# A change to a kernel

A Trainium2 kernel in raw Bass. Each change is traced through the code before it is run; then its result is given, and at the end why.

## The inputs

From the reference program:

~~~python
D_MODEL = 1024
BATCH = 1
SEQ = 256
DEPTH = 2
HEAD_DIM = 64
LRU_WIDTH = D_MODEL // 2
LRU_BLOCKS = LRU_WIDTH // HEAD_DIM
SB_HEADS = D_MODEL // 256
FOX_HEADS = D_MODEL // 256
SB_WIDTH = SB_HEADS * HEAD_DIM
FOX_WIDTH = FOX_HEADS * HEAD_DIM
D_MIX = LRU_WIDTH + SB_WIDTH + FOX_WIDTH
CONV_WIDTH = 4
LRU_C = 8.0
D_FF = 2816
Q_BLOCK = 128
N_SUB = 3
EPS = 1e-6
SPLIT_SIZES = (LRU_WIDTH, LRU_WIDTH,
               SB_WIDTH, SB_WIDTH, SB_WIDTH,
               FOX_WIDTH, FOX_WIDTH, FOX_WIDTH,
               FOX_HEADS)
N_IN = sum(SPLIT_SIZES)
SPLIT_POINTS = tuple(int(v) for v in np.cumsum(SPLIT_SIZES)[:-1])
CHUNK = 64
NEG_INF = -1e30
N_MIXERS = 4
GROUP_W = D_MODEL // N_MIXERS
D_MIX_2 = N_MIXERS * GROUP_W
POOL_WINDOWS = (2, 4, 8, 16)
N_POOL_GROUPS = len(POOL_WINDOWS)
POOL_GROUP = GROUP_W // N_POOL_GROUPS
CA_HEADS = GROUP_W // HEAD_DIM
CA_LEFT_CHUNKS = 8
CA_MAX_REL = 256
CA_REL_SIZE = CHUNK + CA_MAX_REL
SA_HEADS = GROUP_W // HEAD_DIM
def setup_inputs(seed=0):
    out = dict(first_inputs(seed))
    for name, value in second_inputs(seed + 1).items():
        if name != "x":
            out[name + "_2"] = value
    return out
def setup_inputs(seed=0):
    import zlib
    import numpy as np
    out = dict(_drawn_inputs(seed))
    spreads = {}
    factors = {'b_rgate': 8.0,
     'b_igate': 8.0,
     'g_mix_2': 3.311,
     'pool_scale_2': 4.66,
     'ca_rel_2': 2.877,
     'mla_g_cq_2': 8.0,
     'mla_g_ckv_2': 7.61,
     'g_group_2': 4.321,
     'g_ffn_2': 4.576}
    for name, (base, spread) in spreads.items():
        noise = np.random.default_rng([zlib.crc32(name.encode()), seed]).standard_normal(out[name].shape)
        drawn = base * np.exp(spread * noise) if base else spread * noise
        out[name] = jnp.asarray(drawn.astype(out[name].dtype))
    for name, factor in factors.items():
        out[name] = (out[name] * factor).astype(out[name].dtype)
    return out
~~~

## The kernel

This version passes the check below. Parts that the changes do not touch are left out, as marked.

~~~python
from contextlib import ExitStack
import numpy as np
import concourse.bass as bass
from concourse import mybir
F32 = mybir.dt.float32
F32R = mybir.dt.float32r
ALU = mybir.AluOpType
ACT = mybir.ActivationFunctionType
AX = mybir.AxisListType
D = 1024
S = 256
KD = 8
# ... lines 13 to 23 left out
    at, out = 0, {}
# ... lines 25 to 39 left out
VEC, NVEC = columns(VEC_SPEC)
SUBS = [("ffn", 0, 0), ("mix1", 0, 1), ("ffn", 0, 2), ("ffn", 1, 0), ("mix1", 1, 1), ("ffn", 1, 2),
# ... lines 42 to 55 left out
NADA = 120
FFN_AT = {n: j for j, n in enumerate(n for n in range(NSUB) if SUBS[n][0] == "ffn")}
ATT0 = {1: 0, 4: 2, 6: 4, 8: 10}
TR0 = {1: 0, 4: 3, 6: 6, 8: 15}
# ... lines 60 to 67 stand in the diff
def ada_halves(n, t):
    halves = range(2 * ADA_N[n])
    ticks = NF - 3 if n == NSUB - 1 else NTICK["ffn"] - 3
    return [half_panel(n, q) for q in halves if 3 + q * ticks // len(halves) == t]
def build(nc, A):
    ctx = ExitStack()
    with ctx:
        def sb(name, shape, dtype=F32):
            return ctx.enter_context(nc.sbuf_tensor(name, shape, dtype))
        def sem(name):
            return ctx.enter_context(nc.semaphore(name))
        PS = ctx.enter_context(nc.psum_tensor("PS", [128, 8, 512], F32))
# ... lines 80 to 88 left out
        SQ = sb("SQ", [128, KD, S])
# ... lines 90 to 93 left out
        VC = sb("VC", [128, NVEC])
        MOD = sb("MOD", [128, 240])
        AB = sb("AB", [128, 88])
        SM_ = sb("SMALL", [128, 188])
# ... lines 98 to 104 left out
        s_slot = [sem(f"s_slot{i}") for i in range(NSLOT)]
        s_const, s_const_rest, s_vec, s_xload = sem("s_const"), sem("s_const_rest"), sem("s_vec"), sem("s_xload")
        s_gates, s_mlaw, s_poolw = sem("s_gates"), sem("s_mlaw"), sem("s_poolw")
        s_toe_sa, s_toe_ca, s_out = sem("s_toe_sa"), sem("s_toe_ca"), sem("s_out")
        s_toe_hi, s_toe_lo = sem("s_toe_hi"), sem("s_toe_lo")
        s_hi, s_lo, s_half = sem("s_hi"), sem("s_lo"), sem("s_half")
        s_cload, s_cspread, s_cb, s_mod, s_modh = (sem("s_" + k) for k in ("cload", "cspread", "cb", "mod", "modh"))
        s_astep, s_dstep = sem("s_astep"), sem("s_dstep")
        s_xr, s_xg, s_xgl, s_fss, s_frs, s_fa, s_fd = (sem("s_" + k) for k in ("xr", "xg", "xgl", "fss", "frs", "fa", "fd"))
        s_cc, s_mod0, s_ab0 = (sem("s_" + k) for k in ("cc", "mod0", "ab0"))
        s_xt, s_x0, s_sq, s_ss, s_r = sem("s_xt"), sem("s_x0"), sem("s_sq"), sem("s_ss"), sem("s_r")
        s_xn, s_hh, s_hl = sem("s_xn"), sem("s_hh"), sem("s_hl")
        s_ab, s_yh, s_yl, s_psum, s_free, s_early = (sem("s_" + k) for k in ("ab", "yh", "yl", "psum", "free", "early"))
        s_pstep, s_lamr = sem("s_pstep"), sem("s_lamr")
        s_silu, s_glu, s_ah, s_al = sem("s_silu"), sem("s_glu"), sem("s_ah"), sem("s_al")
        s_op, s_x = sem("s_op"), sem("s_x")
        s_lam, s_lame, s_wfa, s_exact = sem("s_lam"), sem("s_lame"), sem("s_wfa"), sem("s_exact")
        s_prep, s_wfh, s_zero1, s_zero2 = sem("s_prep"), sem("s_wfh"), sem("s_zero1"), sem("s_zero2")
        s_proj = sem("s_proj")
        s_asc, s_amx, s_aex = sem("s_asc"), sem("s_amx"), sem("s_aex")
        s_atr, s_apt, s_apv = sem("s_atr"), sem("s_apt"), sem("s_apv")
        s_gnsq, s_gnsum, s_gnss, s_gnr = sem("s_gnsq"), sem("s_gnsum"), sem("s_gnss"), sem("s_gnr")
        s_gny, s_gnh, s_gnl = sem("s_gny"), sem("s_gnh"), sem("s_gnl")
        s_u, s_gate, s_gelusq, s_gelup, s_gelu, s_sig, s_lrut, s_lrue = (sem("s_" + k) for k in (
            "u", "gate", "gelusq", "gelup", "gelu", "sig", "lrut", "lrue"))
        s_om, s_mult, s_ylru = sem("s_om"), sem("s_mult"), sem("s_ylru")
        s_wf, s_fabs, s_fln, s_F = sem("s_wf"), sem("s_fabs"), sem("s_fln"), sem("s_F")
        s_fxsq, s_fxss, s_fxr, s_fox = sem("s_fxsq"), sem("s_fxss"), sem("s_fxr"), sem("s_fox")
        s_z, s_zl, s_zs, s_zh, s_zr, s_cum, s_ze, s_spv, s_fsel = (sem("s_" + k) for k in (
            "z", "zl", "zs", "zh", "zr", "cum", "ze", "spv", "fsel"))
        s_tk, s_relu, s_wsum, s_sel = sem("s_tk"), sem("s_relu"), sem("s_wsum"), sem("s_sel")
        s_savt, s_sav, s_krp, s_gcq, s_msq, s_mss, s_mr, s_rq, s_mn, s_rope, s_qkr = (sem("s_" + k) for k in (
            "savt", "sav", "krp", "gcq", "msq", "mss", "mr", "rq", "mn", "rope", "qkr"))
        s_mq, s_mk, s_mv, s_mkv, s_mlamask = (sem("s_" + k) for k in ("mq", "mk", "mv", "mkv", "mlamask"))
# ... lines 139 to 144 stand in the diff
        def vec(name, i=0, n=1):
            return VC[:, VEC[name] + i:VEC[name] + i + n]
        ident, ones, bd, partner, causal = (const(n) for n in (
            "ident", "ones", "bd", "partner", "causal"))
        eps = const("eps")
        ident1 = identr[:, :].bitcast(F32)
        one = const("one")
        chunk_of = (const("chunk")[:, 128:256], const("chunk")[:, 0:256])
        def v3(ap, a):
            return ap.rearrange("p (a s) -> p a s", a=a)
# ... lines 155 to 217 left out
        SBV = v3(scr(512), 2)
        FXV = v3(scr(512), 2)
        PT = v3(scr(1536), 3)
        SBL = [v3(scr(768), 2) for _ in range(2)]
        Scratch.at = max(Scratch.at, 2 * NF * S + 1536)
# ... lines 223 to 239 left out
        Scratch.at = SCR_N - 512
        JK = scr(256)
        Scratch.at = 0
        scr(4096)
        YH = nc.alloc_sbuf_tensor_at("YH", [128, KD, S], F32R, offset=scr_at)
        YL = nc.alloc_sbuf_tensor_at("YL", [128, KD, S], F32R, offset=scr_at + 4 * KD * S)
# ... lines 246 to 270 left out
        Scratch.at = max(Scratch.at, 2 * NF * S + 1536)
# ... lines 272 to 283 left out
        OT = [SQ[:, 4 + i, :] for i in range(4)]
        XG = v3(SCR[:, 13000:15048], KD)
        OUT = SCR[:, 15200:17248].rearrange("p (t d) -> p t d", t=2)
        stat = [SM_[:, 32 + 16 * i:48 + 16 * i] for i in range(4)]
# ... lines 288 to 294 left out
        def softmax_of(t):
            return v3(P_SM[t], 4)
# ... lines 297 to 312 left out
        def ends_in(n, u):
            kt = depth_of(n)
# ... lines 315 to 328 left out
        def out_banks(n, r):
            return (((0, 1, 2, 3), (4, 5, 0, 1)) if SUBS[n][0] == "mix1" else ((0, 1), (2, 3, 0, 1)))[r]
        def out_bank2(n, r, c):
# ... lines 332 to 345 stand in the diff
            e.dma_start(VC[:, :], A["vecs"]).then_inc(s_vec, 16)
            e.dma_start(CN[:, FIRST:], A["consts"][:, FIRST:]).then_inc(s_const, 16)
            crow = A["crow"]
# ... lines 349 to 378 left out
        def _(e):
# ... lines 380 to 383 left out
            def table_rest(k, low, table, high):
                for h in range(4):
                    e.wait_ge(s_toe_hi, 4 * k + h + 1)
                    e.tensor_tensor(low[:, h, :], table[:, h, :], high[:, h, :].bitcast(F32), ALU.subtract).then_inc(s_toe_lo, 1)
# ... lines 388 to 392 left out
            def square_sums(m):
                for c in range(1, KD if m < NSUB else KD - 1):
# ... lines 395 to 397 left out
                    e.tensor_tensor(SQ[:, c, :], SQ[:, c - 1, :], SQ[:, c, :], ALU.add).then_inc(s_psum, 1)
            def softplus():
                z, x, s_, q_, p_ = SM_[:, 128:136], SM_[:, 136:144], SM_[:, 164:172], SM_[:, 172:180], SM_[:, 180:188]
                count = 0
                def step(ins):
                    nonlocal count
                    count += 1
                    ins.then_inc(s_pstep, 1)
                    e.wait_ge(s_pstep, count)
# ... lines 407 to 424 left out
            def forget_rests():
                for l in range(2):
                    e.wait_ge(s_wfa, l + 1)
                    e.tensor_tensor(WF[:, l, 32:64], vec(f"wf{l}", 0, 32), WF[:, l, 0:32].bitcast(F32), ALU.subtract).then_inc(s_wfh, 1)
            def wide_pools(n):
                l, cnt = SUBS[n][1], v3(const("cnt"), 2)
                count = 5 * l
                def step(ins):
                    nonlocal count
                    count += 1
                    ins.then_inc(s_pwide, 1)
                    e.wait_ge(s_pwide, count)
                e.wait_ge(s_zero2, 6)
                e.wait_ge(s_proj, PROJ0[n] + 7)
# ... lines 439 to 446 left out
                e.tensor_tensor(U2[:, 1, :], U2[:, 1, :], PU[:, 1, 16:272], ALU.subtract).then_inc(s_pmixg, 1)
            cleared = [(buf, 0.0) for buf in (QH, KH, SAK, PU, TSA)] + [(TCA, -BIG)]
            def remainders(n):
                j = FFN_AT[n]
                for f in range(NF):
                    e.wait_ge(s_ah, NF * j + f + 1)
                    e.tensor_tensor(AL[:, f, :], G6[:, 3 + f % 3, :], AH[:, f, :].bitcast(F32), ALU.subtract).then_inc(s_al, 1)
# ... lines 454 to 458 left out
            for n, (kind, l, _) in enumerate(SUBS):
                if n > 0:
                    e.wait_ge(s_xn, 8 * n + 1)
                if kind == "ffn":
                    remainders(n)
                if kind == "mix1":
# ... lines 465 to 470 stand in the diff
                    row = A[f"pscale{l}"]
                    e.dma_start(PSR, bass.AP(tensor=row.tensor, offset=row.offset, ap=[[0, 128], [1, 256]])).then_inc(s_poolw, 16)
                    wide_pools(n)
# ... lines 474 to 481 left out
                if n == 7:
                    e.wait_ge(s_asc, ATT0[6] + 6)
# ... lines 484 to 489 left out
        def _(e):
            def mm(out, lhsT, rhs, start=True, stop=True, skip=False):
                return e.matmul(out, lhsT, rhs, start=start, stop=stop, skip_group_check=skip)
# ... lines 493 to 629 left out
            def columns(n, u, b, freed, between=None):
                if freed:
                    e.wait_ge(s_proj, PROJ0[n] + freed)
# ... lines 633 to 636 left out
            def tokens(n, u, b, freed, between):
                e.wait_ge(s_proj, PROJ0[n] + freed)
# ... lines 639 to 655 left out
            def turned_out(n, o):
                e.wait_ge(s_od, o + 1)
                if tile_ahead(n, o) >= 0:
                    e.wait_ge(s_ol, tile_ahead(n, o) + 1)
                for c in range(2):
                    last = e.transpose(PS[:, turn_bank(n, o), 256 + 128 * c:384 + 128 * c], OT[o % 4][:, 128 * c:128 * c + 128], ident1)
                last.then_inc(s_ot, 1)
            def out_round(n, r, between):
                ks, hr = ROUNDS[SUBS[n][0]][r], down_half(n) + r * len(ROUNDS[SUBS[n][0]][0])
                m8 = 8 * MIX_AT[n]
                for c in range(KD):
# ... lines 667 to 673 left out
                    if r == 0 and c == (6 if SUBS[n][0] == "mix1" else 7):
                        narrow(out, YH[:, ks[0], :])
                    for j, k in enumerate(ks):
                        i = len(ks) * c + j
                        h = hr + i // 8
                        wh, wl = (v3(w, KD) for w in half_of(h))
                        if i % 8 == 0:
# ... lines 681 to 686 stand in the diff
                        mm(out, wh[:, i % 8, :], YL[:, k, :], start=False, stop=False)
                        if i % 8 == 0:
                            e.wait_ge(s_lo, h + 1)
                        last = mm(out, wl[:, i % 8, :], YH[:, k, :], start=False, stop=j == len(ks) - 1)
# ... lines 691 to 707 left out
            def out_proj(n, xh, xl, ready):
                kt = depth_of(n)
# ... lines 710 to 740 left out
            def ffn(n):
# ... lines 742 to 745 left out
                for f in range(BEGIN // 2 if n == 0 else 0, NF):
                    if f >= 5:
                        e.wait_ge(s_glu, NF * j + f - 4)
                    for part in range(2):
# ... lines 750 to 752 left out
                        elif n > 0 and f < 2:
                            early(n, 2 * f + part, 2 + 2 * f + part)
                        else:
                            cols(2 * (UNIT0[n] + f) + part, n, PS[:, up_bank(f), 256 * part:256 * part + 256],
                                 n > 0 and f == 2 and part == 0, part == 0 and f in paced)
# ... lines 758 to 764 stand in the diff
                        e.wait_ge(s_proj, p0 + 2)
                    e.wait_ge(s_u, 4 * l + i + 1)
                    w = SW1.rearrange("p (g i n) -> p g i n", g=2, i=4)
# ... lines 768 to 783 left out
                def fox_score(t):
                    s3 = score_bank(n, (2, 4)[t], t)
                    per = 4 // (t + 1)
                    for h in range(0, 4, per):
                        mm(s3[:, h:h + per, 128 * t:128 * t + 128], identr[:, :],
                           causalr[:, :].rearrange("p (o k) -> p o k", o=1).to_broadcast([128, per, 128]), start=True, stop=False, skip=True)
                    for h in range(4):
# ... lines 791 to 815 stand in the diff
                        rows = slice(64 * j, 64 * j + 64)
                        mm(PS[:, 2 + 2 * p + j, 0:256], SBK[rows, p, 0:128], SBQ[rows, p, :], start=True, stop=False, skip=True)
                    for j in range(2):
                        rows = slice(64 * j, 64 * j + 64)
                        mm(PS[:, 2 + 2 * p + j, 256:384], SBK[rows, p, 128:256], SBQ[rows, p, 128:256],
                           start=False, stop=False, skip=True).then_inc(s_z, 1)
                def stick_sums(p):
                    e.wait_ge(s_zr, 2 * l + p + 1)
                    for h in (2 * p, 2 * p + 1):
                        c = PS[:, 2 + h, 0:384]
                        for part in (SBH[p], SBR[p]):
                            mm(c, ntrir[:, :], part[:, h % 2, :], start=False, stop=False, skip=True)
                        for part in (SBH[p], SBR[p]):
                            mm(c[:, 128:256], nonesr[:, :], part[:, h % 2, 256:384], start=False, stop=False, skip=True)
                        last = mm(v3(c, 3)[:, 0:3:2, :], identr[:, :],
# ... lines 831 to 852 stand in the diff
                columns(n, 2, 0, 0)
                columns(n, 3, 1, 0, lambda: (gate(0), gate(1), forget(range(4))))
                columns(n, 4, 0, 3, lambda: (gate(2), gate(3), forget(range(4, KD))))
# ... lines 856 to 862 left out
                e.wait_ge(s_sig, 4 * l + 4)
                fox_score(0)
                fox_score(1)
# ... lines 866 to 882 stand in the diff
                l = SUBS[n][1]
                h0 = 2 * UNIT0[n]
                a0, r0, p0, o0 = ATT0[n], TR0[n], PROJ0[n], OUT0[n]
                def latent(u, b, freed):
                    e.wait_ge(s_proj, p0 + freed)
# ... lines 888 to 931 left out
                def latent_sums():
# ... lines 933 to 936 left out
                    mm(PS[:, 6, 0:256], ones, MSQ[:, 2, :]).then_inc(s_mss, 1)
# ... lines 938 to 947 left out
                def scores_free(a):
                    if a > a0:
                        e.wait_ge(s_aex, a)
# ... lines 951 to 1107 left out
        def _(e):
            count = {"step": 0, "half": 0}
            def step(ins):
                count["step"] += 1
                ins.then_inc(s_astep, 1)
                e.wait_ge(s_astep, count["step"])
            def lnexp():
                e.preload_act_table_set(LNEXP)
            def hi_half(i):
                u = i // 2
                if u >= len(units):
                    return
                w = units[u][1]
                e.wait_ge(*landed(("half", i, 0)))
                if i >= EXTRA:
                    e.wait_ge(s_half, (i % NSPLIT if i < EXTRA + NSPLIT else i - NSPLIT) + 1)
                e.activation(half_of(i)[0], slot_of(("half", i, 0))[:, 0:w], ACT.Copy).then_inc(s_hi, 1)
            def hi(u):
                hi_half(2 * u)
                hi_half(2 * u + 1)
# ... lines 1128 to 1150 left out
            def renewed(n, c):
# ... lines 1152 to 1162 left out
                if n + 1 == NSUB and c < KD - 1:
                    e.activation(XG[:, c, :], X[:, c, :], ACT.Copy, scale=vec("gfinal", c)).then_inc(s_xg, 1)
            def down(n):
                for u in range(NTICK[SUBS[n][0]])[-depth_of(n) // 2:]:
# ... lines 1167 to 1170 left out
                    if n == 5 and u in (NF + 2, NF + 3):
                        e.wait_ge(s_toe_sa, 32)
                        for h in (0, 1) if u == NF + 2 else (2, 3):
                            e.activation(TSH[:, h, :], TSA[:, h, :], ACT.Copy).then_inc(s_toe_hi, 1)
                    if n in (5, 7) and u in (NF + 4, NF + 5):
                        e.wait_ge(s_toe_ca, 32 if n == 5 else 64)
                        for h in (0, 1) if u == NF + 4 else (2, 3):
                            e.activation(TCH[:, h, :], TCA[:, h, :], ACT.Copy).then_inc(s_toe_hi, 1)
            def ffn(n):
                j = FFN_AT[n]
                def rounded(f):
                    e.wait_ge(s_glu, NF * j + f + 1)
                    e.activation(AH[:, f, :], G6[:, 3 + f % 3, :], ACT.Copy).then_inc(s_ah, 1)
# ... lines 1184 to 1215 left out
                for f in range(2 if n > 0 else 6, NF):
# ... lines 1217 to 1223 left out
                    if n == 0 and f == 16:
                        e.wait_ge(s_const_rest, 16)
                        for exact, k in ((identr, "ident"), (causalr, "causal"), (sbposr, "sbpos"), (revr, "rev"), (ntrir, "ntri"), (nonesr, "nones")):
                            e.activation(exact[:, :], const(k), ACT.Copy).then_inc(s_exact, 1)
# ... lines 1228 to 1242 left out
            def tile_scale(n, o):
                ss, rs = SM_[:, 112 + o % 2:113 + o % 2], SM_[:, 114 + o % 2:115 + o % 2]
                e.wait_ge(s_o, o + 1)
                step(e.activation(JK, OT[o % 4], ACT.Square, accum_out=ss))
                step(e.activation(ss, ss, ACT.Ln, bias=eps, scale=1.0 / 256))
                e.activation(rs, ss, ACT.Exp, scale=-0.5).then_inc(s_oss, 1)
            def tile_out(n, o):
                at, t = OTILES[SUBS[n][0]][o - OUT0[n]]
                e.wait_ge(s_ot, o + 1)
                for c in range(2):
                    last = e.activation(YH[:, at + c, 128 * t:128 * t + 128], PS[:, turn_bank(n, o), 256 + 128 * c:384 + 128 * c], ACT.Copy,
                                        scale=vec(gains_of(n), at + c))
                last.then_inc(s_oh, 1)
# ... lines 1256 to 1262 stand in the diff
                def gate_out(i):
                    e.wait_ge(s_gate, 4 * l + i + 1)
                    for g in range(2):
                        bias = VEC[f"br{l}"] + 4 * g + i
                        last = e.activation(G[:, i, g, :], PS[:, 2 + i, 256 * g:256 * g + 256], ACT.Sigmoid,
                                            bias=VC[:, bias:bias + 1], scale=1.0)
                    last.then_inc(s_sig, 1)
                def stick_logs(p):
# ... lines 1271 to 1274 left out
                    e.activation(l_, l_, ACT.Ln, bias=one, scale=1.0).then_inc(s_zl, 1)
                def stick_high(p):
                    e.wait_ge(s_zs, 2 * l + p + 1)
                    e.activation(SBH[p][:, :, :], SBS[p], ACT.Copy).then_inc(s_zh, 1)
                def stick_weights(p):
                    e.wait_ge(s_cum, 2 * l + p + 1)
                    e.activation(SBL[p], PS[:, 2 + 2 * p:4 + 2 * p, 0:384], ACT.Exp).then_inc(s_ze, 1)
                def exponents(t):
                    p3, s3, st = softmax_of(t), score_bank(n, (2, 4)[t], t), stat[t]
                    e.wait_ge(s_amx, a0 + t + 1)
                    for h in range(4):
                        last = e.activation(p3[:, h, :], s3[:, h, :], ACT.Exp, bias=st[:, h:h + 1], scale=1.0,
                                            accum_out=st[:, 8 + h:9 + h])
                    last.then_inc(s_aex, 1)
# ... lines 1289 to 1294 stand in the diff
                shifted(n, 0, LX[:, 0:2, 3:259])
                hi_half(2 * u0 + 5)
                hi_half(2 * u0 + 6)
                shifted(n, 1, LX[:, 2:4, 3:259])
                hi_half(2 * u0 + 7)
# ... lines 1300 to 1306 left out
                e.wait_ge(s_proj, p0 + 4)
                e.activation(GT, LG, ACT.Square).then_inc(s_gelusq, 1)
# ... lines 1309 to 1325 left out
                e.activation(F1, F1, ACT.Ln, bias=one[0:4, :], scale=1.0).then_inc(s_fln, 1)
                projected(5, FXR[:, 2:4, :], 1)
                sq = v3(FSQ, 4)
                e.wait_ge(s_proj, p0 + 6)
                e.activation(sq, FXR, ACT.Square).then_inc(s_fxsq, 1)
# ... lines 1331 to 1333 left out
                e.activation(TT, TT, ACT.Exp, scale=0.5).then_inc(s_mult, 1)
                e.wait_ge(s_fxss, l + 1)
                for b in range(2):
                    half = sq[:, 2 * b:2 * b + 2, :]
                    step(e.activation(half, pair(6 + b), ACT.Ln, bias=eps, scale=1.0 / 64))
                    e.activation(half, half, ACT.Exp, scale=-0.5).then_inc(s_fxr, 1)
                projected(6, SBQ, 0, 0.125)
                hi(u0 + 8)
                hi(u0 + 9)
                e.wait_ge(s_half, h0 + 16)
                e.activation(SBK, pair(1), ACT.Copy).then_inc(s_proj, 1)
# ... lines 1345 to 1355 stand in the diff
                step(e.activation(GT[:, 0, :], PS[:, 7, 0:256], ACT.Ln, bias=eps, scale=1.0 / 512))
                e.activation(GT[:, 0, :], GT[:, 0, :], ACT.Exp, scale=-0.5).then_inc(s_gnr, 1)
                by_keys(2)
                stick_logs(1)
                for k in range(4):
                    e.wait_ge(s_gny, 4 * l + k + 1)
                    e.activation(YH[:, k, :], LG[:, k, :], ACT.Copy).then_inc(s_gnh, 1)
# ... lines 1363 to 1380 stand in the diff
                    if c in (2, 3):
                        hi_half(2 * u0 + 26 + c)
                hi_half(2 * u0 + 30)
            def mixer2(n):
                l = SUBS[n][1]
                u0, h0 = UNIT0[n], 2 * UNIT0[n]
                a0, r0, p0, o0 = ATT0[n], TR0[n], PROJ0[n], OUT0[n]
                def landed_in(u):
                    e.wait_ge(s_half, h0 + 2 * u + 2)
                def projected(u, out, b, scale=1.0):
                    landed_in(u)
                    e.activation(out, pair(b), ACT.Copy, scale=scale).then_inc(s_proj, 1)
# ... lines 1393 to 1403 left out
                def exponents2(a, t, scale, turns):
                    p3, s3, s4, st = softmax2_of(a, t), score_bank(n, 2, t), score_pair(2, t), stat[a % 2]
                    at = 4 if a < a0 + 2 else 0
                    e.wait_ge(s_amx, a + 1)
                    e.wait_ge(s_atr, turns)
# ... lines 1409 to 1412 left out
                    last.then_inc(s_aex, 1)
                def by_keys(r, kt, tiles):
                    e.wait_ge(s_atr, r + 1)
                    e.wait_ge(s_apv, tiles)
                    e.activation(PT2[:, kt, :], PS[:, 4 + r % 2, :], ACT.Copy).then_inc(s_apt, 1)
# ... lines 1418 to 1430 left out
                e.activation(SAK[64:128, :], PS[0:64, 0, 0:256], ACT.Copy).then_inc(s_proj, 1)
# ... lines 1432 to 1436 left out
                e.activation(MSQ[:, 0:2, :], pair(1), ACT.Square).then_inc(s_proj, 1)
# ... lines 1438 to 1440 left out
                e.activation(IW, v3(PS[:, 7, 0:256], 2)[:, :, 64:72], ACT.Copy, scale=float(8 ** -0.5 * 64 ** -0.5)).then_inc(s_sav, 1)
                hi(u0 + 5)
                landed_in(4)
                e.activation(MSQ[:, 2, :], PS[:, 0, 0:256], ACT.Square).then_inc(s_msq, 1)
                e.activation(CKV, PS[:, 0, 0:256], ACT.Copy).then_inc(s_proj, 1)
# ... lines 1446 to 1454 left out
                e.activation(rq, rq, ACT.Exp, scale=-0.5).then_inc(s_rq, 1)
                e.activation(MSQ[:, 3, :], MSQ[:, 3, :], ACT.Exp, scale=-0.5).then_inc(s_mr, 1)
# ... lines 1457 to 1460 left out
                e.activation(MV, pair(7), ACT.Copy).then_inc(s_mkv, 1)
# ... lines 1462 to 1591 left out
        def _(e):
            count = {"step": 0}
            def step(ins):
                count["step"] += 1
                ins.then_inc(s_dstep, 1)
                e.wait_ge(s_dstep, count["step"])
            def ts(out, a, s1, s2, op0, op1):
                return e.tensor_scalar(out, a, s1, s2, op0) if s2 is None else e.tensor_scalar(out, a, s1, s2, op0, op1)
            def tt(out, a, b, op):
                return e.tensor_tensor(out, a, b, op)
            def stt(out, a, s, b, op0, op1):
                return e.scalar_tensor_tensor(out=out, in0=a, scalar=s, in1=b, op0=op0, op1=op1)
            def lo_half(i):
                u = i // 2
                if u >= len(units):
                    return
                w = units[u][1]
                wh, wl = half_of(i)
                e.wait_ge(s_hi, i + 1)
                tt(wl, slot_of(("half", i, 0))[:, 0:w], wh.bitcast(F32), ALU.subtract).then_inc(s_lo, 1)
# ... lines 1612 to 1614 left out
            def ada_half(i, j):
# ... lines 1616 to 1618 left out
                bias = vec(f"bada{i // 36}", 2 * (i % 36) + j) if i < 72 else vec(f"bmod{(i - 72) // 24}", 2 * ((i - 72) % 24) + j)
# ... lines 1620 to 1623 left out
            def share(n, q):
                if q < 2 * ADA_N[n]:
                    ada_half(*half_panel(n, q))
# ... lines 1627 to 1671 left out
            def down(n):
# ... lines 1673 to 1675 left out
                for t in range(first, NTICK[kind]):
                    if t > NF:
                        lo(UNIT0[n] + t + 1)
                    for c in ends_in(n, t - first):
                        residual(n, c)
                        if n == NSUB - 1 and c == KD - 1:
                            e.wait_ge(s_x, 8 * NSUB)
                            ts(XG[:, c, :], X[:, c, :], vec("gfinal", c), None, ALU.mult, None).then_inc(s_xgl, 1)
# ... lines 1684 to 1733 left out
            def unit_rows(n, o):
                e.wait_ge(s_oss, o + 1)
                ts(OT[o % 4], OT[o % 4], SM_[:, 114 + o % 2:115 + o % 2], None, ALU.mult, None).then_inc(s_od, 1)
            def tile_rest(n, o):
                at, t = OTILES[SUBS[n][0]][o - OUT0[n]]
                q = slice(128 * t, 128 * t + 128)
                e.wait_ge(s_oh, o + 1)
                for c in range(2):
                    last = stt(YL[:, at + c, q], PS[:, turn_bank(n, o), 256 + 128 * c:384 + 128 * c], vec(gains_of(n), at + c),
                               YH[:, at + c, q].bitcast(F32), ALU.mult, ALU.subtract)
                last.then_inc(s_ol, 1)
            def partial(n, c):
                e.wait_ge(*summed2(n, 0, c))
                stt(X[:, c, :], out_bank2(n, 0, c), MOD[:, 24 * n + 16 + c:24 * n + 17 + c], X[:, c, :], ALU.mult,
                    ALU.add).then_inc(s_xp, 1)
            def renewal(n):
# ... lines 1750 to 1752 left out
                for c in range(KD):
                    e.wait_ge(*summed2(n, 1, c))
                    stt(X[:, c, :], out_bank2(n, 1, c), MOD[:, 24 * n + 16 + c:24 * n + 17 + c], X[:, c, :], ALU.mult,
                        ALU.add).then_inc(s_x, 1)
# ... lines 1757 to 1765 left out
                if SUBS[n][0] == "mix1":
                    lo_half(2 * u0 + 28)
                lo_half(2 * u0 + 29)
# ... lines 1769 to 1775 stand in the diff
                    e.wait_ge(s_proj, p0 + i // 2 + 1)
                    step(ts(U[:, i, :], LX[:, i, 3:259], VC[:, cw + 12 + i:cw + 13 + i], VC[:, cbv + i:cbv + i + 1],
                            ALU.mult, ALU.add))
                    for j in (2, 1):
                        step(stt(U[:, i, :], LX[:, i, j:j + 256], VC[:, cw + 4 * j + i:cw + 4 * j + i + 1], U[:, i, :],
                                 ALU.mult, ALU.add))
                    stt(U[:, i, :], LX[:, i, 0:256], VC[:, cw + i:cw + i + 1], U[:, i, :], ALU.mult, ALU.add).then_inc(s_u, 1)
                def head_norms():
                    sq = v3(FSQ, 4)
                    for dst, c, g in ((FQ, 0, SM_[:, 156 + l:157 + l]), (FK, 2, vec(f"gqk{l}", 1))):
                        e.wait_ge(s_fxr, 2 * l + 1 + c // 2)
                        for par in range(2):
                            a = slice(64 * par, 64 * par + 64)
                            last = stt(dst[0:64, par:4:2, :], FXR[a, c:c + 2, :], g[a, :], sq[a, c:c + 2, :], ALU.mult, ALU.mult)
                    last.then_inc(s_fox, 1)
# ... lines 1791 to 1806 stand in the diff
                    step(stt(s_, PS[:, 2 + 2 * p:4 + 2 * p, 0:384], 0.0, SBL[p], ALU.max, ALU.add))
                    for h in range(2):
                        diag = v3(s_[:, h, :], 3)[:, 0:3:2, :]
                        last = tt(diag, diag, const("sb01").rearrange("p (o k) -> p o k", o=1).to_broadcast([128, 2, 128]), ALU.mult)
                    last.then_inc(s_zs, 1)
                def stick_rest(p):
                    e.wait_ge(s_zh, 2 * l + p + 1)
                    tt(SBR[p][:, :, :], SBS[p], SBH[p][:, :, :].bitcast(F32), ALU.subtract).then_inc(s_zr, 1)
# ... lines 1815 to 1831 left out
                tt(GT, GT, LG, ALU.mult).then_inc(s_gelup, 1)
# ... lines 1833 to 1838 left out
                stt(F1, F0, -1.0, F0, ALU.mult, ALU.max).then_inc(s_fabs, 1)
# ... lines 1840 to 1843 left out
                stt(TT, q, 1.0, TT, ALU.add, ALU.mult).then_inc(s_om, 1)
# ... lines 1845 to 1851 left out
                lo(u0 + 7)
                head_norms()
                lo(u0 + 8)
                maxima(0)
# ... lines 1856 to 1863 stand in the diff
                e.wait_ge(s_gelu, l + 1)
                tt(LG, U, GT, ALU.mult).then_inc(s_ylru, 1)
                stick_softplus(0)
                e.wait_ge(s_gnsq, l + 1)
                step(tt(GT[:, 0:2, :], GT[:, 0:2, :], GT[:, 2:4, :], ALU.add))
                tt(GT[:, 0, :], GT[:, 0, :], GT[:, 1, :], ALU.add).then_inc(s_gnsum, 1)
                lo(u0 + 10)
                stick_rest(0)
# ... lines 1872 to 1909 stand in the diff
                renewal(n)
            def mixer2(n):
                l = SUBS[n][1]
                u0 = UNIT0[n]
                a0, r0, p0, o0 = ATT0[n], TR0[n], PROJ0[n], OUT0[n]
# ... lines 1915 to 1935 left out
                def selected(t):
# ... lines 1937 to 1939 left out
                    ts(WKR[t][:, :], wk, BIG, -BIG, ALU.mult, ALU.add).then_inc(s_sel, 1)
                def key_turn():
                    cos, sin = const("cos"), const("sin")
                    k1, k2 = ROT[64:96, 0:256], ROT[64:96, 256:512]
                    e.wait_ge(s_proj, p0 + 3)
# ... lines 1945 to 1947 left out
                    tt(KH[64:96, :, :], k1.rearrange("p (o s) -> p o s", o=1).to_broadcast([32, 4, 256]),
                       k2.rearrange("p (o s) -> p o s", o=1).to_broadcast([32, 4, 256]), ALU.add).then_inc(s_qkr, 1)
# ... lines 1950 to 1959 left out
                def latent_norm():
                    e.wait_ge(s_mr, l + 1)
                    stt(CKV, CKV, vec(f"gckv{l}"), MSQ[:, 3, :], ALU.mult, ALU.mult).then_inc(s_mn, 1)
                def maxima2(a, t, scaled=False):
                    st = stat[a % 2]
# ... lines 1965 to 1977 left out
                def inverses(a):
                    st = stat[a % 2]
                    e.wait_ge(s_aex, a + 1)
# ... lines 1981 to 1984 left out
                def values_out(a, o):
                    st = stat[a % 2]
                    e.wait_ge(s_apv, a + 1)
                    tile_free(o)
                    tt(v3(OT[o % 4], 4), v3(PS[:, 6, 0:256], 4),
                       st[:, 12:16].rearrange("p (h o) -> p h o", o=1).to_broadcast([128, 4, 64]), ALU.mult).then_inc(s_o, 1)
                def pooled(t, o):
                    e.wait_ge(s_poolmm, 2 * l + t + 1)
                    tile_free(o)
                    tt(OT[o % 4], PS[:, 6, 0:256], PSR, ALU.mult).then_inc(s_o, 1)
                def narrow_pools():
                    cnt = v3(const("cnt"), 2)
                    e.wait_ge(s_zero2, 6)
                    e.wait_ge(s_proj, p0 + 7)
# ... lines 1999 to 2261 left out
        part, at = {}, 0
# ... lines 2263 to 2311 left out
~~~

## The check

Each version is built for the chip and then run in the instruction-level simulator with its race detector on. The run must end, and the outputs must be finite and agree with the reference within bounds. A version can fail by a data race, a semaphore race, a deadlock, NaN or inf, wrong values, a read of memory that it has not written, or a refusal by the build. The simulator fills memory that was never written with NaN and refuses most reads of bytes that still belong to an earlier tile.

## Change 1, to the kernel above

~~~diff
--- before.py
+++ after.py
@@ -60,8 +60,9 @@
 MIX_AT = {1: 0, 4: 1, 6: 2, 8: 3}
 PROJ0 = {1: 0, 4: 10, 6: 20, 8: 30}
 ROUNDS = {"mix1": ((0, 1, 2, 3), (6, 7, 4, 5)), "mix2": ((6, 7, 0, 1), (4, 5, 2, 3))}
-OTILES = {"mix1": ((6, 0), (6, 1), (4, 0), (4, 1)), "mix2": ((6, 0), (0, 0), (6, 1), (0, 1), (4, 0), (4, 1), (2, 0), (2, 1))}
-OUT0 = {1: 0, 4: 4, 6: 8, 8: 16}
+OTILES = {"mix2": ((6, 0), (0, 0), (6, 1), (0, 1), (4, 0), (4, 1), (2, 0), (2, 1))}
+BRANCH_AT = (6, 4)
+OUT0 = {6: 0, 8: 8}
 SHARE_AT = {"mix1": (21, 21, 21, 23), "mix2": (21, 22, 23, 23)}
 def half_panel(n, q):
     return FIRST_ADA + sum(ADA_N[:n]) + q // 2, q % 2
@@ -139,6 +140,8 @@
         s_pmix, s_pmixg, s_pwide, s_poolmm = sem("s_pmix"), sem("s_pmixg"), sem("s_pwide"), sem("s_poolmm")
         s_o, s_oss, s_od, s_ot, s_oh, s_ol = (sem("s_" + k) for k in ("o", "oss", "od", "ot", "oh", "ol"))
         s_op2, s_xp = sem("s_op2"), sem("s_xp")
+        s_pn, s_inv = sem("s_pn"), sem("s_inv")
+        s_bsq, s_badd, s_bss, s_br, s_by, s_bh, s_bl = (sem("s_" + k) for k in ("bsq", "badd", "bss", "br", "by", "bh", "bl"))
         def const(name, n=None, rows=128):
             n = n or dict(CONST_SPEC)[name]
             return CN[0:rows, CONST[name]:CONST[name] + n]
@@ -332,14 +335,20 @@
             banks = out_banks(n, r)
             return PS[:, banks[c % len(banks)], 0:256]
         def turn_bank(n, o):
-            o -= OUT0[n]
-            return 6 + o % 2 if SUBS[n][0] == "mix1" else (7, 7, 7, 7, 7, 7, 4, 5)[o]
+            return (7, 7, 7, 7, 7, 7, 4, 5)[o - OUT0[n]]
         def tile_ahead(n, o):
             return max([b for b in range(OUT0[n], o) if turn_bank(n, b) == turn_bank(n, o)], default=-1)
         def up_bank(f):
             return 2 + f if f < 2 else (7, 0, 1, 2, 3)[(f - 2) % 5]
         def gains_of(n):
             return f"gmix{SUBS[n][1]}" if SUBS[n][0] == "mix1" else f"ggroup{SUBS[n][1]}"
+        def branch_out(i):
+            return v3(PS[:, 6 + i, :], 2)
+        def branch_sums(i):
+            return PS[:, 7 - i, 0:256]
+        squares, root = SQ[:, 2:4, :], SQ[:, 3, :]
+        def branch_unit(i):
+            return SQ[:, 4 + 2 * i:6 + 2 * i, :]
         block = ctx.enter_context(nc.Block())
         @block.sync
         def _(e):
@@ -465,6 +474,10 @@
                     e.dma_start(SW1[:, :], A[f"gates{l}"]).then_inc(s_gates, 16)
                     e.wait_ge(s_lrut, l + 1)
                     e.tensor_tensor(GT, GT, LG, ALU.mult).then_inc(s_gelu, 1)
+                    for t in range(2):
+                        e.wait_ge(s_inv, 2 * l + t + 1)
+                        inverse = stat[t][:, 12:16].rearrange("p (h o) -> p h o", o=1).to_broadcast([128, 4, 128 * (t + 1)])
+                        e.tensor_tensor(softmax_of(t), softmax_of(t), inverse, ALU.mult).then_inc(s_pn, 1)
                 if kind == "mix2":
                     e.dma_start(SW2[:, 0:1536], A[f"mla{l}"]).then_inc(s_mlaw, 16)
                     e.dma_start(SW2[:, 1536:1792], A[f"poolw{l}"]).then_inc(s_poolw, 16)
@@ -681,6 +694,8 @@
                             e.wait_ge(s_hi, h + 1)
                         if c == 0 and SUBS[n][0] == "mix1" and k < 4:
                             e.wait_ge(s_gnl, 4 * SUBS[n][1] + k + 1)
+                        elif c == 0 and SUBS[n][0] == "mix1":
+                            e.wait_ge(s_bl, 2 * SUBS[n][1] + BRANCH_AT.index(k - k % 2) + 1)
                         elif c == 0:
                             e.wait_ge(s_ol, tile_ready(n, k))
                         mm(out, wh[:, i % 8, :], YH[:, k, :], start=j == 0, stop=False)
@@ -758,7 +773,7 @@
                 out_proj(n, lambda k: AH[:, k, :], lambda k: AL[:, k, :], lambda k: e.wait_ge(s_al, NF * j + k + 1))
             def mixer1(n):
                 l = SUBS[n][1]
-                a0, r0, p0, o0 = ATT0[n], TR0[n], PROJ0[n], OUT0[n]
+                a0, r0, p0 = ATT0[n], TR0[n], PROJ0[n]
                 def gate(i):
                     if i == 0:
                         e.wait_ge(s_gates, 16 * (l + 1))
@@ -791,25 +806,33 @@
                         last = mm(s3[:, h, :], FQ[0:100, h, 128 * t:128 * t + 128], FK[0:100, h, 0:128 * (t + 1)],
                                   start=False, stop=True, skip=True)
                     last.then_inc(s_asc, 1)
-                def fox_turn(t):
-                    e.wait_ge(s_aex, a0 + t + 1)
-                    for kt in range(t + 1):
-                        r = t + kt
-                        if r == 2:
-                            e.wait_ge(s_apt, r0 + 1)
-                        for h in range(4):
-                            last = e.transpose(PS[:, 6 + r % 2, 128 * h:128 * h + 128], softmax_of(t)[:, h, 128 * kt:128 * kt + 128], ident1)
-                        last.then_inc(s_atr, 1)
+                def fox_turn(t, kt):
+                    e.wait_ge(s_pn, 2 * l + t + 1)
+                    r = t + kt
+                    if r == 2:
+                        e.wait_ge(s_apt, r0 + 1)
+                    for h in range(4):
+                        last = e.transpose(PS[:, 6 + r % 2, 128 * h:128 * h + 128], softmax_of(t)[:, h, 128 * kt:128 * kt + 128], ident1)
+                    last.then_inc(s_atr, 1)
+                def by_channels(i, p, values, early_keys, late_keys):
+                    out = branch_out(i)[:, p, :]
+                    for j in range(2):
+                        mm(v3(out[64 * j:64 * j + 64, :], 2), values(0, 2 * p + j), early_keys(j), start=True, stop=False, skip=True)
+                    for j in range(2):
+                        last = mm(out[64 * j:64 * j + 64, 128:256], values(1, 2 * p + j), late_keys(j), start=False, stop=True, skip=True)
+                    return last
                 def fox_values():
                     e.wait_ge(s_apt, r0 + 3)
                     e.wait_ge(s_proj, p0 + 9)
                     e.wait_ge(s_gnr, l + 1)
-                    for t in range(2):
-                        for h in range(4):
-                            for kt in range(t + 1):
-                                last = mm(PS[:, 6 + t, 64 * h:64 * h + 64], PT[:, t + kt, 128 * h:128 * h + 128],
-                                          FXV[:, kt, 64 * h:64 * h + 64], start=kt == 0, stop=kt == t)
+                    for p in range(2):
+                        last = by_channels(0, p, lambda kt, h: FXV[:, kt, 64 * h:64 * h + 64],
+                                           lambda j: PT[:, 0:2, 256 * p + 128 * j:256 * p + 128 * j + 128],
+                                           lambda j: PT[:, 2, 256 * p + 128 * j:256 * p + 128 * j + 128])
                         last.then_inc(s_apv, 1)
+                def branch_squares(i):
+                    e.wait_ge(s_badd, 2 * l + i + 1)
+                    mm(branch_sums(i), ones, squares[:, 0, :]).then_inc(s_bss, 1)
                 def stick_scores(p):
                     e.wait_ge(s_aex, a0 + p + 1)
                     for j in range(2):
@@ -831,22 +854,23 @@
                                   sbposr[:, :].rearrange("p (o k) -> p o k", o=1).to_broadcast([128, 2, 128]),
                                   start=False, stop=True, skip=True)
                     last.then_inc(s_cum, 1)
-                def stick_values(t):
+                def stick_values():
                     e.wait_ge(s_ze, 2 * l + 2)
                     e.wait_ge(s_proj, p0 + 10)
-                    for h in range(4):
-                        for kt in range(t + 1):
-                            q = 128 * (t + kt)
-                            last = mm(PS[:, 4 + t, 64 * h:64 * h + 64], SBL[h // 2][:, h % 2, q:q + 128], SBV[:, kt, 64 * h:64 * h + 64],
-                                      start=kt == 0, stop=kt == t)
+                    e.wait_ge(s_br, 2 * l + 1)
+                    for p in range(2):
+                        last = by_channels(1, p, lambda kt, h: SBV[:, kt, 64 * h:64 * h + 64],
+                                           lambda j: v3(SBL[p][:, j, 0:256], 2), lambda j: SBL[p][:, j, 256:384])
                     last.then_inc(s_spv, 1)
                 def recurrence_sums():
                     e.wait_ge(s_apt, r0 + 2)
                     e.wait_ge(s_gnsum, l + 1)
                     mm(PS[:, 7, 0:256], ones, GT[:, 0, :]).then_inc(s_gnss, 1)
                 def beside_sbv():
-                    fox_turn(1)
+                    fox_turn(0, 0)
+                    fox_turn(1, 0)
                     stick_scores(1)
+                    fox_turn(1, 1)
                     recurrence_sums()
                 for p in range(4):
                     early(n, p, 2 + p)
@@ -866,17 +890,15 @@
                 def beside_fxv():
                     e.wait_ge(s_proj, p0 + 8)
                     stick_scores(0)
-                    fox_turn(0)
                 tokens(n, 8, 0, 7, beside_fxv)
                 tokens(n, 9, 1, 8, beside_sbv)
                 stick_sums(0)
                 fox_values()
                 out_round(n, 0, {
                     0: (lambda: e.wait_ge(s_proj, p0 + 10),),
-                    1: (lambda: stick_sums(1), lambda: turned_out(n, o0), lambda: turned_out(n, o0 + 1), lambda: e.wait_ge(s_ze, 2 * l + 1)),
-                    2: (lambda: stick_values(0), lambda: stick_values(1)),
-                    5: (lambda: turned_out(n, o0 + 2), lambda: turned_out(n, o0 + 3)),
-                    7: (lambda: e.wait_ge(s_o, o0 + 4),),
+                    1: (lambda: stick_sums(1), lambda: branch_squares(0), lambda: e.wait_ge(s_ze, 2 * l + 1)),
+                    2: (stick_values,),
+                    4: (lambda: branch_squares(1),),
                 })
                 out_round(n, 1, {})
             def mixer2(n):
@@ -1256,7 +1278,7 @@
             def mixer1(n):
                 l = SUBS[n][1]
                 u0, h0 = UNIT0[n], 2 * UNIT0[n]
-                a0, r0, p0, o0 = ATT0[n], TR0[n], PROJ0[n], OUT0[n]
+                a0, r0, p0 = ATT0[n], TR0[n], PROJ0[n]
                 def projected(u, out, b, scale=1.0):
                     e.wait_ge(s_half, h0 + 2 * u + 2)
                     e.activation(out, pair(b), ACT.Copy, scale=scale).then_inc(s_proj, 1)
@@ -1289,6 +1311,17 @@
                 def by_keys(r):
                     e.wait_ge(s_atr, r0 + r + 1)
                     e.activation(PT[:, r, :], PS[:, 6 + r % 2, :], ACT.Copy).then_inc(s_apt, 1)
+                def branch_squared(i):
+                    e.wait_ge(*((s_spv, l + 1) if i else (s_apv, a0 + 2)))
+                    e.activation(squares, branch_out(i), ACT.Square).then_inc(s_bsq, 1)
+                def branch_root(i):
+                    e.wait_ge(s_bss, 2 * l + i + 1)
+                    step(e.activation(root, branch_sums(i), ACT.Ln, bias=eps, scale=1.0 / 256))
+                    e.activation(root, root, ACT.Exp, scale=-0.5).then_inc(s_br, 1)
+                def branch_high(i):
+                    e.wait_ge(s_by, 2 * l + i + 1)
+                    at = BRANCH_AT[i]
+                    e.activation(YH[:, at:at + 2, :], branch_unit(i), ACT.Copy).then_inc(s_bh, 1)
                 F1 = FT[0:4, 1, :]
                 hi_half(2 * u0 + 4)
                 normalised(n)
@@ -1345,11 +1378,11 @@
                 exponents(0)
                 exponents(1)
                 stick_logs(0)
-                by_keys(0)
                 projected(8, FXV, 0)
                 e.wait_ge(s_ylru, l + 1)
                 e.activation(GT, LG, ACT.Square).then_inc(s_gnsq, 1)
                 hi(u0 + 10)
+                by_keys(0)
                 by_keys(1)
                 stick_high(0)
                 e.wait_ge(s_gnss, l + 1)
@@ -1363,18 +1396,17 @@
                 stick_weights(0)
                 projected(9, SBV, 1)
                 stick_high(1)
-                tile_scale(n, o0)
-                tile_scale(n, o0 + 1)
+                branch_squared(0)
                 stick_weights(1)
-                hi(u0 + 11)
-                tile_out(n, o0)
-                tile_out(n, o0 + 1)
-                tile_scale(n, o0 + 2)
-                tile_scale(n, o0 + 3)
+                branch_root(0)
+                hi_half(2 * u0 + 22)
+                branch_high(0)
+                branch_squared(1)
+                hi_half(2 * u0 + 23)
+                branch_root(1)
                 hi_half(2 * u0 + 24)
-                tile_out(n, o0 + 2)
+                branch_high(1)
                 hi_half(2 * u0 + 25)
-                tile_out(n, o0 + 3)
                 hi(u0 + 13)
                 for c in range(KD):
                     renewed(n, c)
@@ -1769,7 +1801,7 @@
             def mixer1(n):
                 l = SUBS[n][1]
                 u0 = UNIT0[n]
-                a0, r0, p0, o0 = ATT0[n], TR0[n], PROJ0[n], OUT0[n]
+                a0, p0 = ATT0[n], PROJ0[n]
                 cw, cbv = VEC[f"convw{l}"], VEC[f"convb{l}"]
                 F0, F1 = FT[0:4, 0, :], FT[0:4, 1, :]
                 def conv(i):
@@ -1791,16 +1823,22 @@
                 def maxima(t):
                     e.wait_ge(s_asc, a0 + t + 1)
                     e.tensor_reduce(stat[t][:, 0:4], score_bank(n, (2, 4)[t], t), AX.X, ALU.max, negate=True).then_inc(s_amx, 1)
-                def fox_tile(t):
+                def inverse(t):
                     st = stat[t]
                     e.wait_ge(s_aex, a0 + t + 1)
-                    step(e.reciprocal(st[:, 12:16], st[:, 8:12]))
-                    e.wait_ge(s_apv, a0 + t + 1)
-                    tt(v3(OT[t], 4), v3(PS[:, 6 + t, 0:256], 4),
-                       st[:, 12:16].rearrange("p (h o) -> p h o", o=1).to_broadcast([128, 4, 64]), ALU.mult).then_inc(s_o, 1)
-                def stick_tile(t):
-                    e.wait_ge(s_spv, 2 * l + t + 1)
-                    e.tensor_copy(OT[2 + t], PS[:, 4 + t, 0:256]).then_inc(s_o, 1)
+                    e.reciprocal(st[:, 12:16], st[:, 8:12]).then_inc(s_inv, 1)
+                def branch_sum(i):
+                    e.wait_ge(s_bsq, 2 * l + i + 1)
+                    tt(squares[:, 0, :], squares[:, 0, :], squares[:, 1, :], ALU.add).then_inc(s_badd, 1)
+                def branch_units(i):
+                    e.wait_ge(s_br, 2 * l + i + 1)
+                    for c in range(2):
+                        last = stt(branch_unit(i)[:, c, :], branch_out(i)[:, c, :], vec(gains_of(n), BRANCH_AT[i] + c), root, ALU.mult, ALU.mult)
+                    last.then_inc(s_by, 1)
+                def branch_rest(i):
+                    e.wait_ge(s_bh, 2 * l + i + 1)
+                    at = BRANCH_AT[i]
+                    tt(YL[:, at:at + 2, :], branch_unit(i), YH[:, at:at + 2, :].bitcast(F32), ALU.subtract).then_inc(s_bl, 1)
                 def stick_softplus(p):
                     s_ = SBS[p]
                     e.wait_ge(s_zl, 2 * l + p + 1)
@@ -1856,8 +1894,10 @@
                 lo_half(2 * u0 + 18)
                 maxima(1)
                 lo_half(2 * u0 + 19)
+                inverse(0)
                 e.wait_ge(s_mult, l + 1)
                 step(tt(TT, TT, U, ALU.mult))
+                inverse(1)
                 for i in range(3):
                     e.tensor_tensor_scan(U[:, i, :], AA[:, i, :], TT[:, i, :], 0.0, ALU.mult, ALU.add)
                 step(e.tensor_tensor_scan(U[:, 3, :], AA[:, 3, :], TT[:, 3, :], 0.0, ALU.mult, ALU.add))
@@ -1872,38 +1912,32 @@
                 e.wait_ge(s_gnr, l + 1)
                 for k in range(4):
                     stt(LG[:, k, :], LG[:, k, :], vec(f"gmix{l}", k), GT[:, 0, :], ALU.mult, ALU.mult).then_inc(s_gny, 1)
-                share(n, 0)
                 stick_softplus(1)
                 for k in range(4):
                     e.wait_ge(s_gnh, 4 * l + k + 1)
                     tt(YL[:, k, :], LG[:, k, :], YH[:, k, :].bitcast(F32), ALU.subtract).then_inc(s_gnl, 1)
-                fox_tile(0)
-                fox_tile(1)
                 stick_rest(1)
-                unit_rows(n, o0)
-                unit_rows(n, o0 + 1)
+                branch_sum(0)
+                share(n, 0)
                 share(n, 1)
                 share(n, 2)
-                lo_half(2 * u0 + 22)
                 gates(n)
                 partial(n, 0)
+                branch_units(0)
+                lo_half(2 * u0 + 22)
                 partial(n, 1)
+                branch_sum(1)
+                branch_rest(0)
                 lo_half(2 * u0 + 23)
-                stick_tile(0)
-                stick_tile(1)
                 partial(n, 2)
-                tile_rest(n, o0)
-                tile_rest(n, o0 + 1)
-                unit_rows(n, o0 + 2)
-                unit_rows(n, o0 + 3)
+                partial(n, 3)
+                branch_units(1)
+                lo_half(2 * u0 + 24)
+                branch_rest(1)
+                partial(n, 4)
+                lo_half(2 * u0 + 25)
                 share(n, 3)
-                partial(n, 3)
-                lo_half(2 * u0 + 24)
-                partial(n, 4)
-                tile_rest(n, o0 + 2)
                 partial(n, 5)
-                tile_rest(n, o0 + 3)
-                lo_half(2 * u0 + 25)
                 partial(n, 6)
                 partial(n, 7)
                 gains(n + 1)
~~~

### Trace

1. Hunks in order.
 - Tables: `OTILES` loses mix1, `BRANCH_AT = (6, 4)`, `OUT0 = {6: 0, 8: 8}`.
 - New semaphores: s_pn, s_inv, s_bsq to s_bl.
 - Helpers: `branch_out(i)` is bank 6+i, `branch_sums(i)` is bank 7-i, squares SQ[2:4], root SQ[3], units SQ[4:8].
 - Pool: scales softmax in place.
 - PE: wait on s_bl; `fox_turn` split and moved; values by channel in banks 6 and 7; new sums; s_o wait removed.
 - ACT: `by_keys(0)` later, branch squares, root and high part replace tile work.
 - DVE: inverses earlier, branch work, shares later.

2. Pool scaling. `fox_score` slices give score width 128(t+1), and `p3[:, h, :]` takes `s3[:, h, :]`, so softmax_of(t) is [128,4,128(t+1)], as the broadcast requires. All operands are SBUF fp32. `inverse(t)` waits `s_aex >= a0+t+1`, then increments s_inv; Pool waits 2l+t+1, then increments s_pn. PE waits 2l+t+1: for l=1, t=1 this is 4. Every byte is ordered ACT, DVE, Pool, PE. Reciprocal and multiply sit on different engines with a semaphore between.

3. Can the early inverses block DVE? `maxima(0)` and `maxima(1)` precede them. ACT reaches `exponents(0)` after s_mult and SBK, and needs only s_amx. Pool signals s_gelu before its new loop, and DVE needs s_gelu later. No cycle.

4. Turns. r=0 uses bank 6, r=1 bank 7, r=2 bank 6 after `s_apt >= r0+1`. ACT now issues `projected(8)`, the s_ylru wait, Square, `hi(u0+10)`, then by_keys(0). Does `fox_turn(1, 1)` wait on something PE still owes? `projected(8)` needs tokens 8, which precede. s_ylru needs the scans, gelu and inverses, which precede. `hi(u0+10)` already stood before by_keys(1), for which `recurrence_sums` waits inside the same callback, so this adds no new kind of dependency. by_keys(1) needs fox_turn(1, 0), issued before. No cycle.

5. Softmax tile 0 now lives across the FXV write. P_SM's allocation is left out. Softmax tile 1 already lived across that write, and the printed SBV, FXV and PT come from consecutive `scr` calls. Nothing printed shows an overlap with tile 0.

6. Fox values. For p=0, j=1, h=1: lhsT is FXV[:,0,64:128], rhs is PT[:,0:2,128:256], output is partitions 64:128, columns 0:256. PT slots 0 and 1 are (query tile 0, key 0) and (query 1, key 0); slot 2 adds key tile 1 into columns 128:256. For p=1, h=3 the slice is 384:512. The result is channels by queries, 128 channels per p, correct for chunks 6+p. The output starts at partition 0 or 64, legal column positions by the Trainium skill's tensor engine page.

7. Do the start flags lose a partial sum? The Trainium skill's PSUM page says a first matmul clears the bank over the written quadrants only. j=0 covers quadrants 0 and 1, j=1 quadrants 2 and 3; both late adds follow. p=1 clears bits after p=0 is complete, leaving its data. The sums stand. The stick version takes SBL columns 0:256 and 256:384, matching the old `128 * (t + kt)`.

8. Counts. s_apv rises twice per layer, matching `a0 + 2`. s_spv rises once after the p loop, matching `l + 1`. s_bl for k=6,7 is 2l+1; for k=4,5 `BRANCH_AT.index(4)` gives 2l+2. Mix2's tile_free and tile_ready bodies are left out; numbers based on the new OUT0 start at 0 in both wait and increment wherever printed.

9. Bank 6: fox values after `s_apt >= r0+3`, read by ACT squares, then by DVE units(0). `branch_squares(1)` overwrites it after s_badd=2l+2. Chain: s_by 1, ACT high(0), squared(1), s_bsq 2, s_badd 2. Ordered. Bank 7: recurrence sums read before s_gnr; branch_sums(0) read before s_br; `stick_values` waits `s_br, 2l+1`. Its later reader, units(1), precedes s_bl=2l+2, which round 1 waits for. Ordered.

10. The removed `s_o, o0+4` wait guarded banks 4 and 5, whose last use before round 1 is now stick sums. Their reader is `stick_weights(1)`, and `stick_values` waits `s_ze >= 2l+2`. Banks 2 and 3 keep the `2l+1` wait. Closed.

11. SQ. squared(0) writes SQ[2:4], DVE sums into SQ[2], PE reads it. ACT writes root in SQ[3] after s_bss, so DVE has finished SQ[3]. squared(1) overwrites root only after s_by 1, when units(0) has read it. SQ[2] was released by s_bss 1. Units use SQ[4:6] and SQ[6:8] separately; rest(1) precedes renewal on DVE. Other aliases of SQ[2:4] in left-out lines are unknown.

12. Numbers. Squares of two chunks are added, `ones` sums partitions, then scale 1/256, Ln, Exp(-0.5): RMS over 256 channels. Gains are 6+c and 4+c. Each stt has one PSUM input, a [P,1] scalar and SBUF root. YH is the rounded copy, YL the remainder.

13. Queue simulation, round 0 with weight halves 20 to 23. PE: stick_sums(1) needs s_zr 2; DVE does stick_rest(1) before branch_sum(0). ACT squared(0) needs s_apv, already issued. PE squares(0) follows s_badd 1; ACT weights(1) needs s_cum 2, already issued. Root(0) and half 22 precede high(0), which needs partial(0) then units(0); c=0 is done. squared(1), then DVE partial(1), sum(1), rest(0); PE key 4 gets s_badd 2. Channels 0 to 3 need only halves 20 and 21. DVE lo 23 needs ACT hi 23, issued before root(1). units(1) needs s_br 2; partial(2) and partial(3) belong to finished channels. lo 24 follows hi 24, issued before high(1). Channels 4 to 7 need halves 22 and 23 and partials 0 to 3, all issued earlier. No loop.

14. Delayed shares: their panels stand at position 21, ahead of half 22. DVE's wait before them, s_bsq 1, depends on halves up to 21 only. share 3 follows lo 25, two halves past its panel; NSLOT is left out, and no printed line shows a shortage.

15. No printed fault remains. The riskiest access is the reuse of bank 6 by branch_sums(1), closed by `s_badd >= 2l+2` behind s_by. Remaining doubt lies in left-out scratch aliases and slot counts. The forecast is a pass.

Verdict before the run: it passes the check (chance of passing: 82 in 100).

### Result

The version passed the check. It also gave the right result on a Trainium2 chip.

## Why change 1 passed

A near version deadlocked:

~~~text
DeadlockException: Deadlock detected!
simulate(): machine quiescent with 30 timeline(s) still parked — deadlock:
  core 0 I-1129: parked on SemWait { wait: SyncWait { sync_type: semaphore, id: 121, ant_name: Some("s_lo"), wait_mode: sem_ge_imm, wait_value: Some(339), wait_reg: None }, receive_overhead_ns: 0 }
  core 0 I-11828: parked on SemWait { wait: SyncWait { sync_type: semaphore, id: 175, ant_name: Some("s_apt"), wait_mode: sem_ge_imm, wait_value: Some(7), wait_reg: None }, receive_overhead_ns: 29 }
[cut]
~~~

From that version to this one:

~~~diff
--- before.py
+++ after.py
@@ -830,5 +830,5 @@
                                            lambda j: PT[:, 0:2, 256 * p + 128 * j:256 * p + 128 * j + 128],
                                            lambda j: PT[:, 2, 256 * p + 128 * j:256 * p + 128 * j + 128])
-                    last.then_inc(s_apv, 1)
+                        last.then_inc(s_apv, 1)
                 def branch_squares(i):
                     e.wait_ge(s_badd, 2 * l + i + 1)
@@ -1313,5 +1313,5 @@
                     e.activation(PT[:, r, :], PS[:, 6 + r % 2, :], ACT.Copy).then_inc(s_apt, 1)
                 def branch_squared(i):
-                    e.wait_ge(*((s_spv, l + 1) if i else (s_apv, l + 1)))
+                    e.wait_ge(*((s_spv, l + 1) if i else (s_apv, a0 + 2)))
                     e.activation(squares, branch_out(i), ACT.Square).then_inc(s_bsq, 1)
                 def branch_root(i):
~~~

The easiest place to break is the running count of `s_apv`, which both kinds of mixer share. `ATT0` is 0, 2, 4, 10 for sublayers 1, 4, 6, 8, so each mix1 must raise `s_apv` by 2. The new channel layout has pairs `p` in place of query tiles, and `last.then_inc(s_apv, 1)` inside `for p in range(2)` keeps two increments. The total is 2 after sublayer 1 and 4 after sublayer 4, which meets `a0 + 2` both times and gives mixer2 its base of 4.

The near version raised it once after the loop and made its own wait `l + 1`. Both mix1 sublayers then passed with 1 and 2. Sublayer 6 started two short, while mixer2 still waits for a global count in `values_out`, `e.wait_ge(s_apv, a + 1)`, and for `e.wait_ge(s_apv, tiles)` in `by_keys`, whose calls stand in left-out lines. The parked `s_apt` wait for 7 fits: `TR0[6]` is 6, so 7 is sublayer 6's first key-turn copy, which ACT issues behind that `s_apv` wait. Likely ACT is held there; the cut message does not print an `s_apv` wait. The parked `s_lo` wait is likely a follower. The deciding rule, a cumulative counter with fixed bases, comes from the code.

The trace in hindsight. The forecast was right. Step 8 decided it: "s_apv rises twice per layer, matching `a0 + 2`". Recounted, that is 2 and then 4, and 4 is also `ATT0[6]`, a link to mixer2 that the step left unstated. Steps 5, 11, 14 and the mix2 part of step 8 rested on left-out lines: scratch aliases, other uses of SQ, slot counts, and the `tile_free` and `tile_ready` bodies. Step 13 also assumed the first half used by round 0, since `down_half` is not printed. The simulator pass settles those doubts for the checker, and the right result on the chip is separate evidence for the run made there.

To carry over. When a change regroups the loop that raises a cumulative semaphore, recount the total it leaves for every later sublayer against base tables such as `ATT0`, as well as the edited wait beside it.
